# A change to a kernel

A Trainium2 kernel in raw Bass. Each change is traced through the code before it is run; then its result is given, and at the end why.

## The inputs

From the reference program:

~~~python
D_MODEL = 1024
BATCH = 1
SEQ = 256
DEPTH = 2
N_A = DEPTH // 2
N_B = DEPTH - N_A
N_META = 16
A_EXPAND = 128
A_HEADS = D_MODEL // A_EXPAND
A_DV = D_MODEL // A_HEADS
A_CHUNK = 64
B_HEADS = 16
B_HDIM = D_MODEL // B_HEADS
Q_BLOCK = 128
FG_BIAS_INIT = 2.0
D_FF = ((8 * D_MODEL // 3 + 63) // 64) * 64
CONV_W = 3
EPS = 1e-6
N_MIXERS = 2
N_GDN_LAYERS = (DEPTH + N_MIXERS - 1) // N_MIXERS
N_MLA_LAYERS = DEPTH // N_MIXERS
GDN_HEADS = 8
GDN_HEAD_DIM = 128
GDN_KEY_DIM = GDN_HEADS * GDN_HEAD_DIM
GDN_VALUE_DIM = GDN_HEADS * GDN_HEAD_DIM
GDN_CONV = 4
GDN_CHUNK = 64
GDN_IN = 2 * GDN_KEY_DIM + 2 * GDN_VALUE_DIM + 2 * GDN_HEADS
MLA_HEADS = 8
MLA_NOPE = 128
MLA_ROPE = 64
MLA_V = 128
MLA_Q_RANK = 384
MLA_KV_RANK = 256
MLA_IN = MLA_Q_RANK + MLA_KV_RANK + MLA_ROPE
ROPE_THETA = 10000.0
D_FF_2 = ((8 * D_MODEL + 3 * 256 - 1) // (3 * 256)) * 256
N_MOD = 6
_drawn_inputs = setup_inputs
def setup_inputs(seed=0):
    out = dict(first_inputs(seed))
    for name, value in second_inputs(seed + 1).items():
        if name != "x":
            out[name + "_2"] = value
    return out
def setup_inputs(seed=0):
    import zlib
    import numpy as np
    out = dict(_drawn_inputs(seed))
    spreads = {}
    factors = {'ada_b_2': 4.253,
     'norm_mix_g_2': 7.288,
     'norm_ffn_g_2': 5.751,
     'gdn_norm_g_2': 8.0,
     'mla_q_norm_g_2': 8.0,
     'mla_kv_norm_g_2': 8.0,
     'mla_w_uq_2': 2.704}
    for name, (base, spread) in spreads.items():
        noise = np.random.default_rng([zlib.crc32(name.encode()), seed]).standard_normal(out[name].shape)
        drawn = base * np.exp(spread * noise) if base else spread * noise
        out[name] = __import__('jax').numpy.asarray(drawn.astype(out[name].dtype))
    for name, factor in factors.items():
        out[name] = (out[name] * factor).astype(out[name].dtype)
    return out
~~~

## The kernel

This version passes the check below. Parts that the changes do not touch are left out, as marked.

~~~python
from contextlib import ExitStack
import concourse.bass as bass
from concourse import mybir
F32 = mybir.dt.float32
F32R = mybir.dt.float32r
ALU = mybir.AluOpType
ACT = mybir.ActivationFunctionType
AX = mybir.AxisListType
P = 128
D = 1024
KD = D // P
META = 16
SEQ = 256
T1 = META + SEQ
HEADS = 8
FOX_HEADS = 16
FF_TILES = 22
HALF_FF = FF_TILES // 2
CONV_LEAD = 2
EPS = 1e-6
NEG = -1e30
SLOTS = 4
LEAD = 3
ITEM = 16 * P
# ... lines 25 to 40 left out
A_ITEMS = [f"a_f{g}" for g in range(4)] + [f"a_{x}{g}" for g in range(4) for x in "qv"] + [f"a_g{g}" for g in range(4)]
# ... lines 42 to 50 left out
SOURCE = {"fox_gate": ("fg", 0)} | {f"mq{_g}": ("uq", (_g + 2) % 3) for _g in range(3)}
# ... lines 52 to 57 left out
for _name, _n, _every in (("a_out", 4, 1), ("up0", 22, 4), ("down0", 16, 2), ("up1", 22, 4),
                          ("down1", 16, 2), ("gu0", 22, 2), ("dn0", 1, 1), ("gu1", 8, 2)):
    MOD_HOSTS[_name] = (_at, _every, -(-_n // _every))
# ... lines 61 to 66 stand in the diff
        self.base = 0
    def at(self, n):
        return self.base + n
    def passed(self, n):
        self.base += n
def fused_model(nc, w, params_d, consts_d, hT_d, c_d, pos_d, out_d):
    with ExitStack() as ctx:
        def sbuf(c, name, shape, dt=F32):
            return c.enter_context(nc.sbuf_tensor(name, shape, dt))
# ... lines 76 to 85 left out
        raw = sbuf(ctx, "raw", [P, SLOTS, ITEM])
        w_hi = sbuf(ctx, "w_hi", [P, SLOTS, ITEM], F32R)
        w_lo = sbuf(ctx, "w_lo", [P, SLOTS, ITEM], F32R)
# ... lines 89 to 94 left out
        def par(name, i=0, n=1, p0=0, p1=P):
            if isinstance(i, int):
                return params[p0:p1, PCOL[name] + i:PCOL[name] + i + n]
            return params[p0:p1, bass.ds(i + PCOL[name], n)]
# ... lines 99 to 102 left out
        raw_loaded = [ctx.enter_context(nc.semaphore(f"raw_loaded{s}")) for s in range(SLOTS)]
        hi_split = sig("hi_split")
        lo_split = sig("lo_split")
        item_done = sig("item_done")
        item_out = sig("item_out")
        starts, at = {}, 0
        for name, n, blocks in STREAM:
            starts[name] = (at, n, blocks)
            at += n
        ring_end = at
        mod_turns = [0, 0]
# ... lines 114 to 119 stand in the diff
            while i < hi and (i % SLOTS or i - lo < head):
                body(i, i % SLOTS, i // SLOTS)
                i += 1
            turns = (hi - i) // SLOTS
            if turns >= 2:
                with eng.Fori(0, turns) as t:
                    for s in range(SLOTS):
                        body(t * SLOTS + (i + s), s, t + i // SLOTS)
                i += turns * SLOTS
            while i < hi:
                body(i, i % SLOTS, i // SLOTS)
                i += 1
        def load(sp, name, r, s):
            first, n, blocks = starts[name]
# ... lines 134 to 139 stand in the diff
        mod_used = sig("mod_used")
        mod_made = sig("mod_made")
        def mod_load(sp, room, a, s):
            sp.dma_start(room[:, s, :, :], mod_w[a, :, :].rearrange("p (t k) -> p t k", t=2)).then_inc(mod_loaded[s], 16)
        def mod_column(dve, room, a, s, turn):
# ... lines 145 to 147 left out
            for t in range(2):
                last = dve.tensor_tensor_reduce(out=room[:, s, t, :], in0=room[:, s, t, :], in1=c_row[:, :], scale=1.0,
                                                scalar=0.0, op0=ALU.mult, op1=ALU.add,
                                                accum_out=mod_sum[:, s, t:t + 1])
            last.then_inc(mod_used.sem, 1)
            dve.wait_ge(mod_used.sem, a + 1)
# ... lines 154 to 166 stand in the diff
            if not isinstance(r, int):
                split(eng, r + LEAD, (s + LEAD) % SLOTS, turn + (s + LEAD) // SLOTS, blocks)
            elif r + LEAD < ring_end:
# ... lines 170 to 176 stand in the diff
        class Product:
            def __init__(self, name, tiles, k_tiles, x_hi, x_lo, cols, act_out=None, dve_out=None, pool_out=None,
                         halves=False, signals=(), dve_late=None, act_late=None, entry=None, sums=None,
                         sqrt_next=False, room=None, room_free=None, room_ready=None, squares=None, x_ready=None, x_step=1, x_pair=1, x_off=0,
# ... lines 181 to 186 stand in the diff
                    return bank[4 * ((s + (1 if opened else 0)) % 2) + t]
                mod_first, every, hosts = MOD_HOSTS.get(name, (0, 0, 0))
                limited = not hosts or hosts * every < n
# ... lines 190 to 193 left out
                ahead = LEAD + SLOTS
# ... lines 195 to 200 left out
                if resid:
                    act_out, dve_out, dve_late, pool_out = resid.act_out, resid.dve_out, resid.dve_late, resid.pool_out
                head = max(4 if sums or resid else 2, hosts * every if limited else 0)
# ... lines 204 to 213 left out
                def sync(sp):
                    def step(r, s, turn):
                        if not isinstance(r, int):
                            load(sp, name, r + ahead, (s + ahead) % SLOTS)
                        elif r + ahead < ring_end:
                            load(sp, item_of(r + ahead)[0], r + ahead, (s + ahead) % SLOTS)
                        if hosting(r, s):
                            a, slot, _ = mod_at(s, turn)
                            if not isinstance(a, int) or a + places < mod_first + hosts:
                                sp.wait_ge(mod_used.sem, a + 1)
                                mod_load(sp, room, a + places, slot)
# ... lines 225 to 228 left out
                    if hosts and room_ready:
                        sp.wait_ge(room_ready[0].sem, room_ready[0].at(room_ready[1]))
                    if hosts and mod_first:
# ... lines 232 to 238 stand in the diff
                def scalar(act):
                    def step(r, s, turn):
                        early = not act_late or isinstance(r, int) and r == first + n - 1
                        if resid and isinstance(r, int) and r == first + n - 1:
                            early = False
                        if early:
                            split_ahead(act, split_hi, r, s, turn, first + n, blocks)
                        if root and isinstance(r, int) and r == first:
                            root.act_root(act)
                        if act_out:
                            act_out(act, r - first, (s - first) % SLOTS, lambda t: where(r, s, t))
                        if not early:
                            split_ahead(act, split_hi, r, s, turn, first + n, blocks)
                        if act_late:
                            act_late(act, r - first, (s - first) % SLOTS, lambda t: where(r, s, t))
# ... lines 254 to 262 left out
                def vector(dve):
                    def step(r, s, turn):
                        early = not act_late or isinstance(r, int) and r == first + n - 1
                        if resid and isinstance(r, int) and r == first + n - 1:
                            early = False
                        if early:
                            split_ahead(dve, split_lo, r, s, turn, first + n, blocks)
                        if root and isinstance(r, int) and r == first:
                            root.dve_root(dve)
                        if dve_out:
                            dve_out(dve, r - first, (s - first) % SLOTS, lambda t: where(r, s, t))
                        if not early and not resid:
                            split_ahead(dve, split_lo, r, s, turn, first + n, blocks)
                        if hosting(r, s):
                            mod_column(dve, room, *mod_at(s, turn))
                        if dve_late:
                            dve_late(dve, r - first, (s - first) % SLOTS, lambda t: where(r, s, t))
                        if not early and resid:
                            split_ahead(dve, split_lo, r, s, turn, first + n, blocks)
# ... lines 282 to 284 left out
                        resid.dve_first(dve)
                    steps(dve, name, step, head)
                def gpsimd(pool):
# ... lines 288 to 295 stand in the diff
                            pe.wait_ge(x_ready.sem, x_ready.at(x_step * (k // x_pair + 1) + x_off))
                            for t in range(tiles):
                                o = where(r, s, t)[:, 0:width]
                                b = slice((t * k_tiles + k) * P, (t * k_tiles + k + 1) * P)
                                pe.matmul(o, w_hi[:, s, b], x_hi[:, k, cols[0]:cols[1]], start=k == 0, stop=False)
# ... lines 301 to 304 left out
                    def step(r, s, turn):
                        i = r
                        pe.wait_ge(lo_split.sem, i + 1)
                        if not halves:
                            if not isinstance(i, int) or i >= 2:
                                pe.wait_ge(item_out.sem, i - 1)
                        elif isinstance(i, int) and i <= first + 1:
                            pe.wait_ge(item_out.sem, i - 1)
                        elif (s - first) % 2 == 0:
                            pe.wait_ge(item_out.sem, i - 2)
                        k0 = HALF_FF * ((s - first) % 2) if halves else 0
                        both = (root or opens_both) and isinstance(r, int) and r == first
                        if both:
# ... lines 318 to 324 stand in the diff
                                xk = k0 + k
                                begin = xk == 0
                                end = xk == (FF_TILES if halves else k_tiles) - 1
                                if entry and isinstance(r, int) and r == first and t == 0:
                                    pe.wait_ge(entry.split.sem, entry.split.at(k + 1))
                                if x_ready and isinstance(r, int) and r <= first + 1:
                                    pe.wait_ge(x_ready.sem, x_ready.at(x_step * (xk // x_pair + 1) + x_off))
                                pe.matmul(o, w_hi[:, s, b], x_hi[:, xk, cols[0]:cols[1]], start=begin, stop=False)
                                pe.matmul(o, w_hi[:, s, b], x_lo[:, xk, cols[0]:cols[1]], start=False, stop=False)
                                last = pe.matmul(o, w_lo[:, s, b], x_hi[:, xk, cols[0]:cols[1]], start=False,
                                                 stop=end)
                            if between and t == 0:
                                between(pe, r - first)
                        if both and between:
                            between(pe, 0)
                        last.then_inc(item_done.sem, 1)
                        local = (s - first) % SLOTS
                        j = r - first
                        if sums and halves and local % 2 == 0 and (not isinstance(r, int) or j >= 2):
                            at = turn * (SLOTS // 2) + (s - first - 2) // 2
                            add_up(at, (local // 2 + 1) % 2)
                        if sums and not halves and j >= 1:
                            for t in range(tiles):
                                add_up((j - 1) * tiles + t, (j - 1) % 2 * 2 + t)
                    def add_up(t, slot):
                        pe.wait_ge(branch_squared.sem, branch_squared.at(t + 1))
                        pe.matmul(bank[7][:, 0:width], ones, squares[:, slot, 0:width],
                                  start=isinstance(t, int) and t == 0,
# ... lines 353 to 359 stand in the diff
                def opening(pe, i):
                    r, s = first + i, (first + i) % SLOTS
                    pe.wait_ge(lo_split.sem, r + 1)
# ... lines 363 to 417 left out
        def branch_out(name, tiles, cols, squares, halves):
            width = cols[1] - cols[0]
            def out(act, j, s, where):
# ... lines 421 to 424 left out
                if far:
                    back = (j - 1) // 2 - 1 if halves else (j - 1) * tiles
                    act.wait_ge(branch_summed.sem, branch_summed.at(back))
# ... lines 428 to 431 left out
                for t in range(tiles):
                    at = (j - 1) // 2 if halves else j * tiles + t
                    d = work[:, at, cols[0]:cols[1]] if isinstance(at, int) else work[:, bass.ds(at, 1), cols[0]:cols[1]]
                    act.activation(d, where(t)[:, 0:width], ACT.Copy).then_inc(branch_copied.sem, 1)
                act.wait_ge(branch_copied.sem, branch_copied.at((j + 1) // 2 if halves else (j + 1) * tiles))
                act.sem_inc(item_out.sem, 2 if halves else 1)
            return out
        def item_ready(eng, name, j):
            eng.wait_ge(item_done.sem, j + (starts[name][0] + 1))
        class Streamed:
            def __init__(self, tag, name, halves, gate, squares, x_hi=None, x_lo=None, scale=None, shift=None):
                tiles = 1 if halves else 2
# ... lines 444 to 480 left out
                def act_out(act, j, s, where):
                    if halves and s % 2 == 0:
                        return
                    for t, at, slot in places(j, s):
# ... lines 485 to 487 left out
                        if scale is not None:
                            act.activation(row(x_hi, at, 0, SEQ), row(h, at, META, T1), ACT.Copy,
                                           scale=col(scale, at)).then_inc(high.sem, 1)
# ... lines 491 to 499 left out
                def pool_out(pool, j, s):
                    if halves and s % 2 == 0:
                        return
                    for t, at, slot in places(j, s):
                        pool.wait_ge(squared.sem, squared.at(at + 1))
                        if isinstance(at, int) and at == 0:
                            pool.tensor_copy(total, squares[:, slot, 0:SEQ]).then_inc(gathered.sem, 1)
                        else:
                            pool.wait_ge(gathered.sem, gathered.at(at))
                            pool.tensor_tensor(total, total, squares[:, slot, 0:SEQ], ALU.add).then_inc(gathered.sem, 1)
# ... lines 510 to 512 left out
                def act_root(act):
                    act.wait_ge(summed.sem, summed.at(1))
                    act.activation(std[:, 0:SEQ], bank[7][:, 0:SEQ], ACT.Sqrt, scale=1.0 / D,
                                   bias=eps_col[:, 0:1]).then_inc(rooted.sem, 1)
# ... lines 517 to 527 left out
        class NormEntry:
            def __init__(self, src, n, cols, gain, x_hi, x_lo, shift=None, residual=None, stats=True, count=D,
# ... lines 530 to 544 left out
                def act(act):
                    if normed:
                        act.activation(std[:, c0:c1], bank[7][:, 0:c1 - c0], ACT.Sqrt, scale=1.0 / D,
                                       bias=eps_col[:, 0:1]).then_inc(std_made.sem, 1)
                    if stats:
# ... lines 550 to 556 left out
                        act.activation(std[:, c0:c1], bank[6][:, 0:c1 - c0], ACT.Sqrt, scale=1.0 / count,
                                       bias=eps_col[:, 0:1]).then_inc(std_made.sem, 1)
# ... lines 559 to 570 left out
                def dve(dve):
# ... lines 572 to 577 left out
                    def add(k):
                        dve.wait_ge(weighed.sem, weighed.at(k + 1))
                        dve.tensor_tensor(h[:, k, c0:c1], h[:, k, c0:c1], work[:, k, c0:c1],
                                          ALU.add).then_inc(h_added.sem, 1)
# ... lines 582 to 598 left out
                    elif residual:
                        for k in range(n):
                            dve.scalar_tensor_tensor(h[:, k, c0:c1], work[:, k, c0:c1], residual[0](k),
                                                     h[:, k, c0:c1], ALU.mult, ALU.add).then_inc(h_added.sem, 1)
# ... lines 603 to 629 left out
        class HeadNormEntry:
            def __init__(self, o, n, width, gain, gate, x_hi, x_lo, head_sq):
                names = ("head_squared", "head_summed", "head_logged", "head_rstd", "head_gated", "head_normed", "x_high",
                         "x_split")
                squared, summed, logged, ready, gated, normed, high, x_split = map(sig, names)
                self.split = x_split
                self.counts = [(s_, n) for s_ in (squared, summed, logged, ready, gated, normed, high, x_split)]
                def act(act):
                    def high_part(k):
                        act.wait_ge(normed.sem, normed.at(k + 1))
                        act.activation(x_hi[:, k, 0:width], work[:, k, 0:width], ACT.Copy).then_inc(high.sem, 1)
                    for k in range(n):
                        act.activation(head_sq[:, k, :], o[:, k, :], ACT.Square).then_inc(squared.sem, 1)
                    for k in range(n):
                        act.wait_ge(summed.sem, summed.at(k + 1))
                        act.activation(head_sq[:, k, :], bank[k][:, 0:width], ACT.Ln, scale=1.0 / P,
                                       bias=eps_col[:, 0:1]).then_inc(logged.sem, 1)
                    for k in range(n):
                        act.wait_ge(logged.sem, logged.at(k + 1))
                        act.activation(head_sq[:, k, :], head_sq[:, k, :], ACT.Exp, scale=-0.5).then_inc(ready.sem, 1)
# ... lines 650 to 653 left out
                def pool(pool):
                    for k in range(n):
                        pool.tensor_tensor(work[:, k, 0:width], o[:, k, :], gate(k), ALU.mult).then_inc(gated.sem, 1)
# ... lines 657 to 661 left out
                def dve(dve):
                    def low(k):
                        dve.wait_ge(high.sem, high.at(k + 1))
                        dve.tensor_tensor(x_lo[:, k, 0:width], work[:, k, 0:width], x_hi[:, k, 0:width].bitcast(F32),
                                          ALU.subtract).then_inc(x_split.sem, 1)
                    def norm(k):
                        dve.wait_ge(ready.sem, ready.at(k + 1))
                        dve.wait_ge(gated.sem, gated.at(k + 1))
# ... lines 670 to 676 left out
                    low(n - 1)
                self.act, self.dve, self.pe, self.pool = act, dve, pe, pool
            def passed(self):
# ... lines 680 to 685 stand in the diff
        def modulation_scales(parts):
            with nc.Block() as block:
                @block.vector
                def _(dve):
                    for layer, part, gains in parts:
# ... lines 691 to 693 left out
        def up_product(layer, x_hi, x_lo, a_hi, a_lo, cols, up, conv, phase, entry):
            lead = 0 if cols[0] == 0 else CONV_LEAD * conv
            width_in = cols[1] - cols[0]
            width = width_in - lead
            gate = sbuf(phase, f"gate_{up}", [P, 2, width])
            value = sbuf(phase, f"value_{up}", [P, 2, width])
            act_s = sbuf(phase, f"act_{up}", [P, 2, width])
            tapped, conved, silued, multiplied, high, halved = (sig("tapped"), sig("conved"), sig("silued"),
# ... lines 702 to 713 stand in the diff
            def dve_out(dve, j, s, where):
                if not conv:
                    return
# ... lines 717 to 722 stand in the diff
                        else:
                            dve.wait_ge(conved.sem, conved.at(j * 4 + (t + 1)))
                        d = dst[:, s % 2, skip:width]
                        last = dve.scalar_tensor_tensor(
                            d, where(t)[:, lead + skip - back:width_in - back],
                            par("conv", j + ((layer * 3 + tap) * 2 + t) * FF_TILES), d, ALU.mult, ALU.add)
# ... lines 729 to 741 stand in the diff
                    dve.wait_ge(halved.sem, halved.at(j - 1))
                src = value[:, s % 2, :] if conv else where(1)[:, 0:width]
                dve.tensor_tensor(prod[:, s % 2, :], act_s[:, s % 2, :], src, ALU.mult).then_inc(multiplied.sem, 1)
            def pool_out(pool, j, s):
                pool.wait_ge(multiplied.sem, multiplied.at(j + 1))
                hi = a_hi[:, j, :] if isinstance(j, int) else a_hi[:, bass.ds(j, 1), :]
                lo = a_lo[:, j, :] if isinstance(j, int) else a_lo[:, bass.ds(j, 1), :]
                pool.tensor_copy(hi, prod[:, s % 2, :]).then_inc(high.sem, 1)
                pool.wait_ge(high.sem, high.at(j + 1))
                pool.tensor_tensor(lo, prod[:, s % 2, :], hi.bitcast(F32), ALU.subtract).then_inc(halved.sem, 1)
# ... lines 752 to 763 stand in the diff
            z = sbuf(phase, f"z_{name}", [P, 4, SEQ + 2])
            act_s = sbuf(phase, f"act_{name}", [P, 2, SEQ])
            prod = sbuf(phase, f"prod_{name}", [P, 2, SEQ])
            z_made, silued, multiplied, high, halved = (sig(x) for x in ("z_made", "silued", "multiplied", "a_high",
                                                                         "a_split"))
            def dve_out(dve, j, s, where):
                item_ready(dve, name, j)
                if not isinstance(j, int) or j >= 2:
                    dve.wait_ge(silued.sem, silued.at(j - 1))
                    dve.wait_ge(multiplied.sem, multiplied.at(j - 1))
                for t in range(2):
                    dve.tensor_tensor(z[:, 2 * (s % 2) + t, :], where(t)[:, 0:SEQ + 2], rstd[:, 0:SEQ + 2],
                                      ALU.mult).then_inc(z_made.sem, 1)
                dve.wait_ge(z_made.sem, z_made.at(j * 2 + 2))
                dve.sem_inc(item_out.sem, 1)
            def act_out(act, j, s, where):
                act.wait_ge(z_made.sem, z_made.at(j * 2 + 1))
                if not isinstance(j, int) or j >= 2:
                    act.wait_ge(multiplied.sem, multiplied.at(j - 1))
                act.activation(act_s[:, s % 2, :], z[:, 2 * (s % 2), 0:SEQ], ACT.Silu,
                               bias=z[:, 2 * (s % 2), SEQ:SEQ + 1]).then_inc(silued.sem, 1)
            def dve_late(dve, j, s, where):
                dve.wait_ge(silued.sem, silued.at(j + 1))
                if not isinstance(j, int) or j >= 2:
                    dve.wait_ge(halved.sem, halved.at(j - 1))
                up = z[:, 2 * (s % 2) + 1, :]
                dve.scalar_tensor_tensor(prod[:, s % 2, :], up[:, 0:SEQ], up[:, SEQ:SEQ + 1], act_s[:, s % 2, :], ALU.add,
                                         ALU.mult).then_inc(multiplied.sem, 1)
            def pool_out(pool, j, s):
                pool.wait_ge(multiplied.sem, multiplied.at(j + 1))
                hi = a_hi[:, j, :] if isinstance(j, int) else a_hi[:, bass.ds(j, 1), :]
                lo = a_lo[:, j, :] if isinstance(j, int) else a_lo[:, bass.ds(j, 1), :]
                pool.tensor_copy(hi, prod[:, s % 2, :]).then_inc(high.sem, 1)
                pool.wait_ge(high.sem, high.at(j + 1))
                pool.tensor_tensor(lo, prod[:, s % 2, :], hi.bitcast(F32), ALU.subtract).then_inc(halved.sem, 1)
            return Product(name, 2, KD, x_hi, x_lo, (0, SEQ + 2), act_out=act_out, dve_out=dve_out, dve_late=dve_late,
                           pool_out=pool_out, root=root, x_ready=root.split, x_off=1, room=one_room,
                           room_free=room_free,
                           signals=(("z_made", 2 * n), ("silued", n), ("multiplied", n), ("a_high", n), ("a_split", n)))
        def down_product(down, a_hi, a_lo, out, scope):
            room = mod_room(scope, down)
            squares = sbuf(scope, f"branch_sq_{down}", [P, 4, T1])
            return Product(down, 1, HALF_FF, a_hi, a_lo, (0, out[1] - out[0]), halves=True, sums=out, sqrt_next=True,
                           squares=squares, room=room, room_free=starts[down][0], x_ready=sig("a_split"),
                           work_free=MOD_HOSTS[down][0])
# ... lines 809 to 812 left out
        class Hgrn:
            def __init__(self, scope, x_hi, x_lo, q, f, v, g):
                k = work
                tiles = [(0, META), (META, P), (META + P, P)]
# ... lines 817 to 827 left out
                lb_max, lb_exp, lb_done = sig("lb_max"), sig("lb_exp"), sig("lb_done")
                half_done, copied_out = sig("half_tile_done"), sig("tile_copied_out")
# ... lines 830 to 834 left out
                silued, cleared = sig("gates_silued"), sig("pool_cleared")
# ... lines 836 to 839 left out
                std_made, rstd_made, gated = sig("std_made"), sig("rstd_made"), sig("lt_made")
# ... lines 841 to 856 left out
                def tile_ready(eng, event):
                    if event[2] % 2:
                        eng.wait_ge(item_done.sem, ring_of(event) + 1)
                    else:
                        eng.wait_ge(half_done.sem, half_done.at(turn[event] // 2 + 1))
                def bank_of(event):
                    return bank[turn[event] % (4 if turn[event] < KD else 2)]
                def tile_taken(eng, event):
                    eng.wait_ge(copied_out.sem, copied_out.at(turn[event] + 1))
                def sync(sp):
                    sp.dma_start(params[:, :], params_d).then_inc(params_in.sem, 16)
                    source, at = SOURCE[A_ITEMS[0]]
                    for i in range(4):
                        sp.dma_start(h[:, 2 * i:2 * i + 2, :], hT_d[:, 2 * i:2 * i + 2, :]).then_inc(h_in[i], 16)
                        if i == 0:
                            sp.dma_start(raw[:, 0, 0:half_item], w[source][at, :, 0:half_item]).then_inc(open_in.sem, 16)
                    sp.dma_start(raw[:, 0, half_item:ITEM], w[source][at, :, half_item:ITEM]).then_inc(raw_loaded[0], 16)
# ... lines 874 to 882 left out
                def tensor(pe):
                    def product_tile(event):
# ... lines 885 to 888 left out
                        elif t == 0 or m == 1:
                            pe.wait_ge(lo_split.sem, r + 1)
# ... lines 891 to 895 left out
                        for k_ in range(KD):
                            w_ = slice((t * KD + k_) * P, (t * KD + k_ + 1) * P)
# ... lines 898 to 902 left out
                        last.then_inc((item_done if t else half_done).sem, 1)
# ... lines 904 to 911 left out
                    def head(i):
# ... lines 913 to 1078 left out
                def scalar(act):
                    def head(i):
                        if i < HEADS:
# ... lines 1082 to 1088 left out
                            act.activation(k_in[:, y, :], b[:, y, :], ACT.Exp, scale=-1.0).then_inc(exped.sem, 1)
# ... lines 1090 to 1095 left out
                        if 2 <= i < HEADS + 2:
# ... lines 1097 to 1101 left out
                            if j == 0:
                                act.wait_ge(cleared.sem, cleared.at(1))
                            both = lambda src, r0, r1: src[r0:r1, P:3 * P].rearrange("p (x c) -> p x c", x=2)
# ... lines 1105 to 1109 left out
                    def high_part(k_):
                        act.wait_ge(h_in[k_ // 2], 16)
                        act.activation(x_hi[:, k_, :], h[:, k_, :], ACT.Copy, scale=gain(k_)).then_inc(x_high.sem, 1)
                    act.wait_ge(eps_set.sem, eps_set.at(1))
                    act.activation(rstd[:, 0:1], eps_col[:, 0:1], ACT.Exp)
                    act.wait_ge(lb_max.sem, lb_max.at(3))
                    act.activation(lb[:, 1:3, :], lb[:, 1:3, :], ACT.Exp).then_inc(lb_exp.sem, 1)
                    act.wait_ge(params_in.sem, 16)
# ... lines 1118 to 1120 left out
                    act.activation(w_hi[:, 0, 0:half_item], raw[:, 0, 0:half_item], ACT.Copy).then_inc(open_hi.sem, 1)
# ... lines 1122 to 1125 left out
                    act.wait_ge(raw_loaded[0], 16)
                    act.activation(w_hi[:, 0, half_item:ITEM], raw[:, 0, half_item:ITEM], ACT.Copy).then_inc(hi_split.sem, 1)
# ... lines 1128 to 1130 left out
                    act.activation(std[:, :], bank[6][:, 0:T1], ACT.Sqrt, scale=1.0 / D,
                                   bias=eps_col[:, 0:1]).then_inc(std_made.sem, 1)
                    for r in range(2, SLOTS):
                        split_hi(act, r, r, 0, 16)
                    for event in order:
                        kind, part, n = event
                        if kind == "tile":
# ... lines 1138 to 1140 left out
                            if part == "f" or part == "g" and n >= 4:
# ... lines 1142 to 1144 left out
                                act.activation(d, d, ACT.Sigmoid if part == "f" else ACT.Silu).then_inc(done.sem, 1)
# ... lines 1146 to 1149 left out
                        elif kind == "gates":
                            act.wait_ge(copied_out.sem, copied_out.at(turn[tile("g", 3)] + 1))
                            act.activation(g[:, 0:4, :], g[:, 0:4, :], ACT.Silu).then_inc(silued.sem, 1)
                            act.wait_ge(c_in.sem, 16)
                            act.activation(c_row[:, :], c_row[:, :], ACT.Silu).then_inc(c_ready.sem, 1)
# ... lines 1155 to 1158 left out
                def gpsimd(pool):
# ... lines 1160 to 1163 left out
                        pool.tensor_tensor(work[:, k_, :], h[:, k_, :], h[:, k_, :], ALU.mult).then_inc(squared.sem, 1)
                    pool.wait_ge(squared.sem, squared.at(KD // 2))
                    pool.tensor_tensor(work[:, 0:2, :], work[:, 0:2, :], work[:, 2:4, :], ALU.add).then_inc(pairs_added.sem, 1)
# ... lines 1167 to 1176 stand in the diff
                                   (turned, HEADS), (copied, HEADS), (masked, HEADS), (ds_done, HEADS),
                                   (stated, n_chunks * HEADS), (o_done, HEADS), (o_out, HEADS), (silued, 5)):
                        s_.passed(n_)
# ... lines 1180 to 1191 left out
        def ffn_layer(layer, cols, gain, up, down, residual, conv, shift=None):
            width = cols[1] - cols[0] - (CONV_LEAD if conv and cols[0] else 0)
# ... lines 1194 to 1206 left out
        class Fox:
            def __init__(self, scope, inner, heads):
# ... lines 1209 to 1266 left out
                closing[tile("gate", 0)] = starts["fox_gate"][0]
                opening = {tile(x, 2 * g): starts[f"fox_{x}{g}"][0] for x in "qkv" for g in range(4)}
                opening[tile("gate", 0)] = starts["fox_gate"][0]
                halves = {event: i for i, event in enumerate(e for e in in_turn if e not in closing)}
                copies = {event: i for i, event in enumerate(e for e in in_turn if e not in split_at)}
                half_done, copied_out = sig("half_tile_done"), sig("tile_copied_out")
# ... lines 1273 to 1298 left out
                def tensor(pe):
# ... lines 1300 to 1314 left out
                            if event == tile("gate", 0):
# ... lines 1316 to 1322 left out
                    def head(i):
# ... lines 1324 to 1542 left out
                            tile_taken(act, tile("gate", 0))
# ... lines 1544 to 1601 left out
        class Gdn:
            def __init__(self, scope, qkvg, both, entry, x_hi, x_lo):
# ... lines 1604 to 1606 left out
                LT, TT = both[:, 0, :, :], both[:, 1, :, :]
# ... lines 1608 to 1621 left out
                G, B, R, BR = 0, 32, 64, 96
# ... lines 1623 to 1655 left out
                def at(pos, kind, *args):
                    plan.append((round(pos, 3), len(plan), kind, args))
# ... lines 1658 to 1825 left out
                        pe.wait_ge(t_new.sem, t_new.at(nth["update", (u, l)] + 1))
# ... lines 1827 to 1849 left out
                        pe.wait_ge(t_new.sem, t_new.at(nth["update", (u, levels - 1)] + 1))
# ... lines 1851 to 2183 left out
        class Mla:
            def __init__(self, scope, angles, positions, z, xq_hi, xq_lo, o_hi, o_lo, squares):
                f = starts["mla_in"][0]
                first = starts[MLA_ITEMS[0]][0]
                H, C = HEADS, P
# ... lines 2189 to 2447 left out
                    dve.wait_ge(mod_made.sem, MOD_HOSTS["gu1"][0])
# ... lines 2449 to 2620 left out
    both = np.stack([fa.reshape(D, FF_TILES, P), fb.reshape(D, FF_TILES, P)], axis=2)
# ... lines 2622 to 2656 left out
    def put(name, v, at=0):
# ... lines 2658 to 2723 left out
~~~

## The check

Each version is built for the chip and then run in the instruction-level simulator with its race detector on. The run must end, and the outputs must be finite and agree with the reference within bounds. A version can fail by a data race, a semaphore race, a deadlock, NaN or inf, wrong values, a read of memory that it has not written, or a refusal by the build. The simulator fills memory that was never written with NaN and refuses most reads of bytes that still belong to an earlier tile. The race detector takes semaphore waits and drains, with what follows from them, as order. Queue order serves between TensorE's matmuls and transposes, except in the row-tile case below; on another engine it does not order a compute instruction's write after an earlier compute instruction's read, whatever the distance. It also counts as data races, when nothing orders them, two engines on one PSUM bank and 32-partition quadrant, reads included; two matmuls from different row tiles of one tiling mode into one bank and quadrant; and two Pool instructions in which different Q7 cores both read or both write the same 16 partitions, the cores being counted from each operand's start partition. A wait on an engine's compute instruction covers its earlier compute instructions. Most reads of SBUF or PSUM bytes last written under another tensor's name are refused, padding included.

## Change 1, to the kernel above

~~~diff
--- before.py
+++ after.py
@@ -61,6 +61,8 @@
     _at += -(-_n // _every)
 MOD_ITEMS = 48
 assert _at == MOD_ITEMS
+SHORT_LAST = ("up0", "up1")
+HALF_P = P // 2
 class Signal:
     def __init__(self, ctx, nc, name):
         self.sem = ctx.enter_context(nc.semaphore(name))
@@ -114,6 +116,8 @@
         def item_of(r):
             for name, (first, n, blocks) in starts.items():
                 if first <= r < first + n:
+                    if name in SHORT_LAST and r == first + n - 1:
+                        blocks = KD
                     return name, first, n, blocks
         def each(eng, lo, hi, body, head=2):
             i = lo
@@ -134,6 +138,11 @@
             if not isinstance(r, int) or r >= SLOTS:
                 sp.wait_ge(lo_split.sem, r - (SLOTS - 1))
             source, at = SOURCE.get(name, (name, 0))
+            if name in SHORT_LAST and isinstance(r, int) and r == first + n - 1:
+                narrow = w[source][r - first, :, :].rearrange("p (b c) -> p b c", c=P)[:, :, 0:HALF_P]
+                sp.dma_start(raw[:, s, 0:KD * P].rearrange("p (b c) -> p b c", c=HALF_P),
+                             narrow).then_inc(raw_loaded[s], 16)
+                return
             sp.dma_start(raw[:, s, 0:blocks * P], w[source][r - first + at, :, :]).then_inc(raw_loaded[s], 16)
         mod_w = w["ada"]
         mod_loaded = [ctx.enter_context(nc.semaphore(f"mod_loaded{s}")) for s in range(2)]
@@ -154,13 +163,26 @@
             at = a * 2
             d = modf[:, at:at + 2] if isinstance(at, int) else modf[:, bass.ds(at, 2)]
             dve.tensor_tensor(d, mod_sum[:, s, :], par("ada_b", at, 2), ALU.add).then_inc(mod_made.sem, 1)
+        def short_item(r):
+            return isinstance(r, int) and item_of(r)[0] in SHORT_LAST and r == item_of(r)[1] + item_of(r)[2] - 1
+        def by_part(s):
+            return raw[:, s, 0:KD * P].rearrange("p (t k c) -> p k t c", t=2, k=KD)
+        def by_block(w_, s):
+            return w_[:, s, 0:KD * P].rearrange("p (k t c) -> p k t c", k=KD, t=2)
         def split_hi(act, r, s, turn, blocks):
             act.wait_ge(raw_loaded[s], (turn + 1) * 16)
             if not isinstance(r, int) or r >= SLOTS:
                 act.wait_ge(item_done.sem, r - (SLOTS - 1))
+            if short_item(r):
+                act.activation(by_block(w_hi, s), by_part(s), ACT.Copy).then_inc(hi_split.sem, 1)
+                return
             act.activation(w_hi[:, s, 0:blocks * P], raw[:, s, 0:blocks * P], ACT.Copy).then_inc(hi_split.sem, 1)
         def split_lo(dve, r, s, turn, blocks):
             dve.wait_ge(hi_split.sem, r + 1)
+            if short_item(r):
+                dve.tensor_tensor(by_block(w_lo, s), by_part(s), by_block(w_hi, s).bitcast(F32),
+                                  ALU.subtract).then_inc(lo_split.sem, 1)
+                return
             dve.tensor_tensor(w_lo[:, s, 0:blocks * P], raw[:, s, 0:blocks * P],
                               w_hi[:, s, 0:blocks * P].bitcast(F32), ALU.subtract).then_inc(lo_split.sem, 1)
         def split_ahead(eng, split, r, s, turn, last, blocks):
@@ -170,7 +192,7 @@
                 split(eng, r + LEAD, (s + LEAD) % SLOTS, turn + (s + LEAD) // SLOTS, item_of(r + LEAD)[3])
         def steps(eng, name, step, head=2):
             first, n, blocks = starts[name]
-            cut = max(first, first + n - LEAD)
+            cut = max(first, first + n - LEAD - (name in SHORT_LAST))
             each(eng, first, cut, step, head)
             for r in range(cut, first + n):
                 step(r, r % SLOTS, r // SLOTS)
@@ -181,6 +203,13 @@
                          resid=None, root=None, work_free=None, before=None, between=None, opened=0, opens_both=False):
                 first, n, blocks = starts[name]
                 width = cols[1] - cols[0]
+                last_item = first + n - 1 if name in SHORT_LAST else None
+                def each_item(eng, step, head):
+                    if last_item is None:
+                        each(eng, first, first + n, step, head)
+                    else:
+                        each(eng, first, last_item, step, head)
+                        step(last_item, last_item % SLOTS, last_item // SLOTS)
                 def where(r, s, t):
                     if halves:
                         return bank[4 * (first % 2) + ((s - first) % SLOTS) // 2]
@@ -232,7 +261,7 @@
                         sp.wait_ge(mod_used.sem, mod_first)
                     for i in range(min(places, hosts)):
                         mod_load(sp, room, mod_first + i, i)
-                    cut = max(first, first + n - ahead)
+                    cut = max(first, first + n - ahead - (last_item is not None))
                     each(sp, first, cut, step, head)
                     for r in range(cut, first + n):
                         step(r, r % SLOTS, r // SLOTS)
@@ -288,8 +317,7 @@
                     if entry and entry.pool:
                         entry.pool(pool)
                     if pool_out:
-                        each(pool, first, first + n,
-                             lambda r, s, turn: pool_out(pool, r - first, (s - first) % SLOTS), head)
+                        each_item(pool, lambda r, s, turn: pool_out(pool, r - first, (s - first) % SLOTS), head)
                 def tensor(pe):
                     def both_tiles(r, s):
                         for k in range(k_tiles):
@@ -318,7 +346,7 @@
                             last = both_tiles(r, s)
                         if both and root:
                             root.pe_root(pe)
-                        for t in range(0 if both else tiles):
+                        for t in range(0 if both else 1 if isinstance(r, int) and r == last_item else tiles):
                             o = where(r, s, t)[:, 0:width]
                             for k in range(opened if isinstance(r, int) and r <= first + 1 else 0, k_tiles):
                                 b = slice((t * k_tiles + k) * P, (t * k_tiles + k + 1) * P)
@@ -353,7 +381,7 @@
                                   stop=isinstance(t, int) and t == KD - 1).then_inc(branch_summed.sem, 1)
                     if entry:
                         entry.pe(pe)
-                    each(pe, first, first + n, step, head)
+                    each_item(pe, step, head)
                     if sums:
                         for t in range(KD - (1 if halves else tiles), KD):
                             add_up(t, 1 if halves else (n - 1) % 2 * 2 + t % 2)
@@ -680,6 +708,7 @@
                 for s_, n_ in self.counts:
                     s_.passed(n_)
         eps_col = sbuf(ctx, "eps_col", [P, 1])
+        conv_last = sbuf(ctx, "conv_last", [P, 6])
         params_in, consts_in, c_in = sig("params_in"), sig("consts_in"), sig("c_in")
         h_in = [ctx.enter_context(nc.semaphore(f"h_in{i}")) for i in range(4)]
         c_ready = sig("c_ready")
@@ -702,12 +731,18 @@
                                                                 sig("multiplied"), sig("a_high"), sig("a_split"))
             first, n, _ = starts[up]
             taps = 4 if conv else 0
+            is_last = lambda j: isinstance(j, int) and j == n - 1
+            both_taps = lambda tap: conv_last[:, layer * 3 + tap:layer * 3 + tap + 1]
             def act_out(act, j, s, where):
                 item_ready(act, up, j)
                 if not conv:
                     return
                 if not isinstance(j, int) or j >= 2:
                     act.wait_ge(multiplied.sem, multiplied.at(j - 1))
+                if is_last(j):
+                    act.activation(gate[:, s % 2, :], where(0)[:, lead:width_in], ACT.Copy,
+                                   scale=both_taps(2)).then_inc(tapped.sem, 1)
+                    return
                 for t, dst in ((0, gate), (1, value)):
                     act.activation(dst[:, s % 2, :], where(t)[:, lead:width_in], ACT.Copy,
                                    scale=par("conv", j + ((layer * 3 + 2) * 2 + t) * FF_TILES)).then_inc(tapped.sem, 1)
@@ -717,6 +752,15 @@
                 for tap in (1, 0):
                     back = 2 - tap
                     skip = max(0, back - lead)
+                    if is_last(j):
+                        if tap == 1:
+                            dve.wait_ge(tapped.sem, tapped.at(j * 2 + 1))
+                        else:
+                            dve.wait_ge(conved.sem, conved.at(j * 4 + 1))
+                        d = gate[:, s % 2, skip:width]
+                        dve.scalar_tensor_tensor(d, where(0)[:, lead + skip - back:width_in - back], both_taps(tap), d,
+                                                 ALU.mult, ALU.add).then_inc(conved.sem, 1)
+                        continue
                     for t, dst in ((0, gate), (1, value)):
                         if tap == 1:
                             dve.wait_ge(tapped.sem, tapped.at(j * 2 + (t + 1)))
@@ -729,13 +773,22 @@
                         last.then_inc(conved.sem, 1)
             def act_late(act, j, s, where):
                 if conv:
-                    act.wait_ge(conved.sem, conved.at(j * 4 + 3))
+                    act.wait_ge(conved.sem, conved.at(j * 4 + (2 if is_last(j) else 3)))
                 if not isinstance(j, int) or j >= 2:
                     act.wait_ge(multiplied.sem, multiplied.at(j - 1))
+                if is_last(j):
+                    act.activation(value[0:HALF_P, s % 2, :], gate[HALF_P:P, s % 2, :], ACT.Copy).then_inc(silued.sem, 1)
+                    act.activation(act_s[0:HALF_P, s % 2, :], gate[0:HALF_P, s % 2, :], ACT.Silu).then_inc(silued.sem, 1)
+                    return
                 src = gate[:, s % 2, :] if conv else where(0)[:, 0:width]
                 act.activation(act_s[:, s % 2, :], src, ACT.Silu).then_inc(silued.sem, 1)
             def dve_late(dve, j, s, where):
-                dve.wait_ge(silued.sem, silued.at(j + 1))
+                dve.wait_ge(silued.sem, silued.at(j + (2 if is_last(j) else 1)))
+                if is_last(j):
+                    dve.wait_ge(halved.sem, halved.at(j - 1))
+                    dve.tensor_tensor(prod[0:HALF_P, s % 2, :], act_s[0:HALF_P, s % 2, :], value[0:HALF_P, s % 2, :],
+                                      ALU.mult).then_inc(multiplied.sem, 1)
+                    return
                 if conv:
                     dve.wait_ge(conved.sem, conved.at(j * 4 + 4))
                 if not isinstance(j, int) or j >= 2:
@@ -752,12 +805,12 @@
             prod = sbuf(phase, f"prod_{up}", [P, 2, width])
             def dve_conv(dve, j, s, where):
                 dve_out(dve, j, s, where)
-                dve.wait_ge(conved.sem, conved.at(j * 4 + 4))
+                dve.wait_ge(conved.sem, conved.at(j * 4 + (2 if is_last(j) else 4)))
                 dve.sem_inc(item_out.sem, 1)
             return Product(up, 2, KD, x_hi, x_lo, cols, act_out=act_out, dve_out=dve_conv, pool_out=pool_out,
                            act_late=act_late, dve_late=dve_late, entry=entry, x_ready=entry.split, opens_both=True, room=one_room,
                            room_ready=(entry.split, KD),
-                           signals=(("tapped", 2 * n), ("conved", 4 * n), ("silued", n), ("multiplied", n),
+                           signals=(("tapped", 2 * n - 1), ("conved", 4 * n - 2), ("silued", n + 1), ("multiplied", n),
                                     ("a_high", n), ("a_split", n)))
         def gated_product(name, x_hi, x_lo, a_hi, a_lo, phase, root, room_free):
             first, n, _ = starts[name]
@@ -1167,10 +1220,17 @@
                     pool.memset(k_tok[:, :, :, :], 0.0)
                     pool.memset(v_tok[:, :, 0, :], 0.0)
                     pool.memset(attn[:, :, 0, :], 0.0).then_inc(cleared.sem, 1)
+                    pool.wait_ge(params_in.sem, 16)
+                    for side in range(2):
+                        rows = slice(HALF_P * side, HALF_P * side + HALF_P)
+                        taps = par("conv", 0, 6 * 2 * FF_TILES).rearrange("p (x h j) -> p x h j", x=6, h=2)
+                        pool.wait_ge(cleared.sem, cleared.at(side + 1))
+                        pool.tensor_copy(conv_last[rows, :],
+                                         taps[0:HALF_P, :, side, FF_TILES - 1]).then_inc(cleared.sem, 1)
                 def passed():
                     for s_, n_ in ((ones_set, 1), (eps_set, 1), (open_in, 16), (open_hi, 1), (open_lo, 1), (x_high, KD),
                                    (x_split, KD), (squared, KD // 2), (late_squared, KD // 2), (pairs_added, 1), (sum_made, 1), (std_made, 1), (rstd_made, 1),
-                                   (gated, HEADS), (lb_max, 3), (cleared, 1), (lb_exp, 1), (lb_done, 4), (half_done, len(turn) // 2),
+                                   (gated, HEADS), (lb_max, 3), (cleared, 3), (lb_exp, 1), (lb_done, 4), (half_done, len(turn) // 2),
                                    (copied_out, len(turn)), (f_made, HEADS), (k_made, HEADS), (logged, HEADS),
                                    (summed, HEADS), (exped, 2 * HEADS), (q_in, HEADS), (k_in_made, HEADS),
                                    (diffed, 2 * HEADS), (diff_exped, HEADS), (k_out_made, HEADS), (kept, HEADS),
~~~

### Trace

1. Hunks, in order.
- Constants: `SHORT_LAST`, `HALF_P` = 64.
- `item_of`: blocks becomes 8 for the last item of up0/up1.
- `load`: a narrow DMA into `raw[:, s, 0:1024]`, incrementing `raw_loaded[s]` by 16.
- `split_hi`/`split_lo`: reordering views over `raw`, `w_hi`, `w_lo`.
- `steps`, `each_item`, sync `cut`: the last item is kept out of dynamic loops.
- PE step: only t = 0 for that item.
- New SBUF tensor `conv_last` [128, 6].
- `act_out`, `dve_out`, `act_late`, `dve_late`, `dve_conv`: last-item branches on `gate`, `value`, `act_s`, `prod`.
- Signal totals: tapped 2n-1, conved 4n-2, silued n+1.
- Hgrn Pool: two copies into `conv_last`, and `cleared` becomes 3.

2. Is the last tile really half full? 8*1024//3 = 2730, rounded up to a multiple of 64 gives 2752 = 21*128 + 64. Item j = 21 thus has 64 real channels. The host lines that pad are left out, but `fa.reshape(D, FF_TILES, P)` needs 2816 columns, and padding at the end puts the real ones in columns 0 to 63.

3. Load layout. The source block is b = t*8+k with 128 columns; the DMA takes 64 of each, 16*64 = 1024 elements, into raw in order (t k c). Both sides have 128 partitions first and a contiguous last dim. `by_part` reads strides k 64, t 512, c 1; `by_block` writes k 128, t 64, c 1. Block k therefore holds 64 gate columns, then 64 value columns. With t = 0 the PE reads `slice(k*P, (k+1)*P)`, up to 1024, exactly the bytes written. The output is gate in partitions 0 to 63 and value in 64 to 127. Three free dims are within what the Trainium skill gives `s3s3d3_tt` (three 3-D patterns), if the partition dim is counted apart, as its start-address and step-pair layout suggests.

4. Can a dynamic step reach the short item with full width? In `steps`, cut = first+22-4 = first+18, so a dynamic r is at most first+17 and r+LEAD at most first+20. In sync, cut = first+22-8 = first+14; a dynamic load is at most first+13+7 = first+20. Item first+21 always arrives as an int, and `short_item` or `load` catches it. `each_item` runs to first+20, then the last as an int. Closed for all five engines.

5. Ring waits. The short branches keep `raw_loaded[s]`, `item_done` r-3 and `hi_split` r+1, and each makes one increment. `load` keeps `lo_split` r-3 ahead of the branch. The next item, a down item, writes its own 11 blocks, so no leftover is read.

6. PE last item. `range(1)` gives 24 matmuls, start at k = 0, and stop falls on the last `w_lo` matmul; `last.then_inc(item_done.sem, 1)` stands. The bank for t = 1 is not touched and nobody reads it in j = 21.

7. Conv counts. Items 0 to 20 give tapped 42 and conved 84. At j = 21 ACT makes tapped 43, and DVE waits at(43). Tap 1 makes conved 85; tap 0 waits at(85), makes 86; `dve_conv` waits at(86), then increments `item_out`. Totals 2n-1 = 43 and 4n-2 = 86 agree. ACT reads the bank before tapped, and DVE reads it only after tapped, so the two engines are not on it together. Could `conv` be false, making the branch read an unwritten gate? `dve_conv` waits on conved unconditionally in the passing code too, so a conv-less product could never have run.

8. Late part. ACT waits conved 86 and multiplied 20, copies `gate[64:128]` to `value[0:64]`, then takes Silu of `gate[0:64]`; silued goes 21, 22, 23. DVE waits at(23), and n+1 = 23. The slot is j%2 = 1, last used by j = 19, whose product is covered by multiplied 20. The copy shifts partitions 64 to 0, both quadrant starts. DVE waits halved 20, so Pool has finished with prod slot 1, and both inputs start at partition 0.

9. Pool then copies `prod[:, 1, :]` over all 128 partitions. What do partitions 64 to 127 hold? Only 0 to 63 were rewritten, so they hold item 19's finite products. They are written bytes of the same tensor, ordered by multiplied. In down they meet weight rows 2752 to 2815. If those rows are zero padding, the contribution is 0 times finite, that is 0. The host line is left out; the rows do not exist in the reference, and 22 tiles need filling. Earlier these activations were zero, so non-zero padding would have been harmless before; this is a place where an unseen line matters.

10. `conv_last` contents. The params index is j + ((layer*3+tap)*2+t)*22, and the view (x h j) with x = 6, h = 2, j = 22 matches. `taps[0:64, :, side, 21]` is [64, 6]; side 0 goes to rows 0 to 63, side 1 to rows 64 to 127. `both_taps` picks layer*3+tap, so each half gets its own taps.

11. Pool cores. Counted from each operand's start, the second copy writes partitions 64 to 127 with cores 0 to 3, whereas a full-width instruction uses cores 4 to 7 there. Before it: the memsets are covered by the wait at(1), and the first copy by at(2). After it: the Pool function ends. Does the next phase order itself? `HeadNormEntry` has ACT and Pool read `o` and the gates with no opening wait, so the passing code relies on the block boundary for order between phases. The same boundary orders ACT's and DVE's later reads of `conv_last`.

12. `cleared`: ACT's at(1) can be met only by the memset, since increments 2 and 3 are issued after waits on 1 and 2. `passed` is now 3. The params wait of 16 matches the DMA. Space grows by 24 bytes a partition plus padding; the total cannot be formed.

13. Hosting. The sync guard `a + places < mod_first + hosts` applies to int steps only, and the items hosted are unchanged.

14. Weighing. No count, layout or order came out wrong. The riskiest access is Pool's full read of `prod` with stale upper rows, which stays finite and is cancelled by zero down rows. Next is the `conv_last` copy across partitions, closed by `pool.wait_ge(cleared.sem, cleared.at(side + 1))` and the block end. The forecast is a pass, with wrong values from down padding as the residual risk.

Verdict before the run: it passes the check (chance of passing: 85 in 100).

### Result

The version passed the check. It also gave the right result on a Trainium2 chip.

## Why change 1 passed

A near version failed with a data race:

~~~text
RaceCondition: Serialization hazard (Pool instruction with Q7 core 4 writing SBUF partitions 64-79 then Pool instruction with Q7 core 0 writing SBUF partitions 64-79): the earlier instruction is Pool instruction #14 and engine Pool is only synchronized with Pool instructions through #10 when the current instruction issues; two Q7 cores both reading, or both writing, the same 16 SBUF partitions at the same time can corrupt data and hang the Pool engine (seen on trn2 hardware). Make the Pool engine wait for the earlier instruction's completion before it issues the current one.
Earlier instruction:
[cut]
~~~

From that version to this one (the hunks that bear on the fault; 5 others are left out):

~~~diff
--- before.py
+++ after.py
@@ -1237,9 +1225,11 @@
                         rows = slice(HALF_P * side, HALF_P * side + HALF_P)
                         taps = par("conv", 0, 6 * 2 * FF_TILES).rearrange("p (x h j) -> p x h j", x=6, h=2)
-                        pool.tensor_copy(conv_last[rows, :], taps[0:HALF_P, :, side, FF_TILES - 1])
+                        pool.wait_ge(cleared.sem, cleared.at(side + 1))
+                        pool.tensor_copy(conv_last[rows, :],
+                                         taps[0:HALF_P, :, side, FF_TILES - 1]).then_inc(cleared.sem, 1)
                 def passed():
                     for s_, n_ in ((ones_set, 1), (eps_set, 1), (open_in, 16), (open_hi, 1), (open_lo, 1), (x_high, KD),
                                    (x_split, KD), (squared, KD // 2), (late_squared, KD // 2), (pairs_added, 1), (sum_made, 1), (std_made, 1), (rstd_made, 1),
-                                   (gated, HEADS), (lb_max, 3), (cleared, 1), (lb_exp, 1), (lb_done, 4), (half_done, len(turn) // 2),
+                                   (gated, HEADS), (lb_max, 3), (cleared, 3), (lb_exp, 1), (lb_done, 4), (half_done, len(turn) // 2),
                                    (copied_out, len(turn)), (f_made, HEADS), (k_made, HEADS), (logged, HEADS),
                                    (summed, HEADS), (exped, 2 * HEADS), (q_in, HEADS), (k_in_made, HEADS),
~~~

The new code could break most easily at the second Pool copy, `pool.tensor_copy(conv_last[rows, :], ...)` with `side` 1. It writes partitions 64 to 127. Its cores are counted from the output's start partition, so core 0 writes 64 to 79. A full-width Pool instruction writes those partitions with core 4.

The near version issued this copy with no wait and no increment. The message reports exactly that pair of cores: instruction #14 with core 4, then core 0, with Pool synchronized only through #10. It does not name the lines. #14 is likely one of the full-width memsets ahead of the copies. The first copy is excluded, since it writes only partitions 0 to 63 with cores 0 to 3.

This version adds `pool.wait_ge(cleared.sem, cleared.at(side + 1))`. The last memset increments `cleared`, so `at(1)` waits for it and for the Pool instructions before it. `at(2)` waits for the first copy. The total passed becomes 3.

The deciding rule comes from the message: two cores must not write the same 16 partitions without a completion wait. The Trainium skill's GPSIMD page agrees that consecutive Pool instructions are no barrier between cores, though its stated case is stale reads.

The narrow load, the reordered split and the last-item counts also agree: `tapped` 43, `conved` 86, `silued` 23. The chip run gave the right result as well.

The trace in hindsight. The forecast was right. Step 11 decided it: it found cores 0 to 3 writing partitions 64 to 127 after full-width instructions, and closed this with the wait at(1). Steps 4, 7 and 8 recount correctly: dynamic items at most first+20, and totals 43, 86 and 23.

Step 2 (channel order) and step 9 (zero down rows) rested on left-out host lines. Step 11 inferred order between phases from the block boundary, and step 13's hosting remark was not traced in full. The passing result settles these for the tested inputs: stale rows of `prod` do no visible harm, and the reordered blocks give right values. Step 14 ranked `prod` above the Pool copy, while the near run shows the copy was the place that broke.

To carry over. When a change adds a Pool instruction whose output starts at another partition than its neighbours' outputs, count the cores from each operand's start, and look for a completion wait on the earlier Pool instruction, even if the two touch different tensors.
